# A change to a kernel

A Trainium2 kernel in raw Bass. Each change is traced through the code before it is run; then its result is given, and at the end why.

## The inputs

From the reference program:

~~~python
D_MODEL = 1024
BATCH = 1
SEQ = 256
DEPTH = 1
DEC_BATCH = 1
DEC_SEQ = 1024
PAST_LEN = 512
GRID_W = 64
HEAD_DIM = 64
ATTN_SCALE = HEAD_DIM ** -0.5
EPS = 1e-6
NA_HEADS = 8
NA_WIDTH = NA_HEADS * HEAD_DIM
NA_KH = 8
NA_KW = 16
NA_QCB = 16
NA_KCB = 32
NA_NCB = GRID_W // NA_QCB
WA_Q_HEADS = 8
WA_KV_HEADS = 2
WA_GROUP = WA_Q_HEADS // WA_KV_HEADS
WA_WIDTH = WA_Q_HEADS * HEAD_DIM
WA_KV_WIDTH = WA_KV_HEADS * HEAD_DIM
WINDOW = 128
WA_BLOCK = 128
ROPE_HALF = HEAD_DIM // 2
ROPE_BASE = 10000.0
IN_SPLITS = (NA_WIDTH, NA_WIDTH, NA_WIDTH, NA_WIDTH,
             WA_WIDTH, WA_KV_WIDTH, WA_KV_WIDTH, WA_WIDTH,
             D_MODEL, D_MODEL)
D_IN = 4 * NA_WIDTH + 2 * WA_WIDTH + 2 * WA_KV_WIDTH + 2 * D_MODEL
kernel_name = "hybrid_natten_swa_diffusion_step"
_drawn_inputs = setup_inputs
def setup_inputs(seed: int = 0) -> dict:
    key = jax.random.key(seed)
    ks = jax.random.split(key, 20)
    f32 = jnp.float32
    nrm = lambda k, shp, s: jax.random.normal(k, shp, f32) * s
    return {
        "x_prompt": nrm(ks[0], (BATCH, SEQ, D_MODEL), 1.0),
        "x_sample": nrm(ks[1], (DEC_BATCH, DEC_SEQ, D_MODEL), 1.0),
        "cache_a_k": nrm(ks[2], (DEC_BATCH, DEPTH, PAST_LEN, NA_HEADS, HEAD_DIM), 1.0),
        "cache_a_v": nrm(ks[3], (DEC_BATCH, DEPTH, PAST_LEN, NA_HEADS, HEAD_DIM), 1.0),
        "cache_b_k": nrm(ks[4], (DEC_BATCH, DEPTH, PAST_LEN, WA_KV_HEADS, HEAD_DIM), 1.0),
        "cache_b_v": nrm(ks[5], (DEC_BATCH, DEPTH, PAST_LEN, WA_KV_HEADS, HEAD_DIM), 1.0),
        "c": nrm(ks[6], (DEC_BATCH, D_MODEL), 1.0),
        "c_ctx": nrm(ks[7], (D_MODEL,), 1.0),
        "w_ada": nrm(ks[8], (DEPTH, D_MODEL, 3 * D_MODEL), D_MODEL ** -0.5),
        "b_ada": nrm(ks[9], (DEPTH, 3 * D_MODEL), 0.02),
        "w_in": nrm(ks[10], (DEPTH, D_MODEL, D_IN), D_MODEL ** -0.5),
        "rpb_a": nrm(ks[11], (DEPTH, NA_HEADS, 2 * NA_KH - 1, 2 * NA_KW - 1), 0.1),
        "sink_b": nrm(ks[12], (DEPTH, WA_Q_HEADS), 0.5),
        "w_br_a": nrm(ks[13], (DEPTH, NA_WIDTH, D_MODEL), NA_WIDTH ** -0.5),
        "w_br_b": nrm(ks[14], (DEPTH, WA_WIDTH, D_MODEL), WA_WIDTH ** -0.5),
        "w_out": nrm(ks[15], (DEPTH, D_MODEL, D_MODEL), D_MODEL ** -0.5),
        "final_norm_g": 1.0 + nrm(ks[16], (D_MODEL,), 0.02),
    }
def setup_inputs(seed=0):
    import zlib
    import numpy as np
    out = dict(_drawn_inputs(seed))
    spreads = {}
    factors = {'cache_a_k': 3.364,
     'cache_a_v': 3.015,
     'cache_b_k': 3.808,
     'cache_b_v': 3.406,
     'rpb_a': 64.0,
     'sink_b': 28.856,
     'final_norm_g': 8.197}
    for name, (base, spread) in spreads.items():
        noise = np.random.default_rng([zlib.crc32(name.encode()), seed]).standard_normal(out[name].shape)
        drawn = base * np.exp(spread * noise) if base else spread * noise
        out[name] = __import__('jax').numpy.asarray(drawn.astype(out[name].dtype))
    for name, factor in factors.items():
        out[name] = (out[name] * factor).astype(out[name].dtype)
    return out
~~~

## The kernel

This version passes the check below. Parts that the changes do not touch are left out, as marked.

~~~python
from contextlib import ExitStack
import numpy as np
import concourse.bass as bass
from concourse import mybir
F32 = mybir.dt.float32
F32R = mybir.dt.float32r
ALU = mybir.AluOpType
ACT = mybir.ActivationFunctionType
AX = mybir.AxisListType
P = 128
D = 1024
KD = D // P
LAT, PROMPT = 1024, 256
TOK = LAT + PROMPT
PAST = 512
HD = 64
# ... lines 17 to 28 left out
NB = KR * KC
# ... lines 30 to 34 left out
VH = 10
UNIT = 320
UNITS = TOK // UNIT
GROUPS = [(0, 512), (512, 512), (1024, 256)]
GATE_BLOCKS = 24
GPP = 3
STEPS = 10
CHUNKS = [1, 1] + [4] * 8
CHUNK0 = [sum(CHUNKS[:s]) for s in range(STEPS)]
NCHUNK = sum(CHUNKS)
def split_mm(eng, out, lhs, rhs, n_k):
    for k in range(n_k):
        for i, (a, b) in enumerate(((0, 0), (0, 1), (1, 0))):
            mm = eng.matmul(out, lhs(a, k), rhs(b, k), start=(k == 0 and i == 0), stop=(k == n_k - 1 and i == 2))
    return mm
def front(nc, io, block, left, right, right_later, ident, scol, hm, wv, wkb, wt, wraw, craw, w_in, w_hi, w_lo):
# ... lines 51 to 77 stand in the diff
        sem(n) for n in ("h_done", "hi_done", "lo_done", "wv_hi", "wv_lo", "wk_hi", "wk_lo"))
# ... lines 79 to 92 stand in the diff
        return XG[g][0] * P, XG[g][1] * P
    @block.sync
    def _(sp):
        def load_x(g):
# ... lines 97 to 167 stand in the diff
                for part in range(2):
                    for kv in range(2):
                        sp.dma_start(io["kb_d"][kv, part], kst[kv * HD:(kv + 1) * HD, part, :].bitcast(F32)
# ... lines 171 to 192 stand in the diff
            if i >= 2:
                pe.wait_ge(h_done, i - 1)
            for t in range(XG[g][1]):
                mm = pe.transpose(t_ps[:, i % 2, t * P:(t + 1) * P], x(g)[:, t, k * P:(k + 1) * P], ident[:, :])
            mm.then_inc(xt_done, 1)
        def keys_chunk(g, k):
            t0, n = tokens(g)
            pe.wait_ge(lo_done, g * KD + k + 1)
            for i, (a, b) in enumerate(((0, 0), (0, 1), (1, 0))):
                mm = pe.matmul(k_ps[:, 0:n], wkb[:, a, k * P:(k + 1) * P], hm[:, b, k, t0:t0 + n],
                               start=(k == 0 and i == 0), stop=(k == KD - 1 and i == 2))
# ... lines 204 to 239 stand in the diff
            value_unit(u)
        for j in range(4):
            transposed(KD + 2 * j)
            transposed(KD + 2 * j + 1)
            value_unit(3 + j)
        value_unit(7)
        pe.wait_ge(k_raw, 1)
        for k in range(KD):
            keys_chunk(1, k)
        for j in range(4):
            value_unit(8 + j)
            transposed(2 * KD + 2 * j)
# ... lines 252 to 264 stand in the diff
            n = XG[g][0] + t
            if t == 0:
                act.wait_ge(x_in[g], 16)
            if n > 0:
                act.wait_ge(sq_done, n)
            act.activation(junk[:, :], x(g)[:, t, :], ACT.Square, accum_out=ss[:, n:n + 1]).then_inc(sq_done, 1)
        def root(g):
            t0, n = XG[g]
# ... lines 273 to 278 stand in the diff
            act.wait_ge(xt_done, i + 1)
            if i >= 2:
                act.wait_ge(lo_done, i - 1)
            act.activation(h32[:, i % 2, 0:n], t_ps[:, i % 2, 0:n], ACT.Identity,
                           bias=modf[:, k, stream:stream + 1], scale=modf[:, KD + k, stream:stream + 1]
                           ).then_inc(h_done, 1)
# ... lines 285 to 307 stand in the diff
        act.wait_ge(eps_set, 1)
# ... lines 309 to 327 stand in the diff
        for j in range(4):
            modulate(KD + 2 * j)
            modulate(KD + 2 * j + 1)
            value(3 + j)
        for t in range(XG[2][1]):
            square(2, t)
        root(2)
# ... lines 335 to 343 left out
        for u in range(16, 2 * TT):
            value(u)
    @block.vector
    def _(dve):
        def normalise(g):
            t0, n = XG[g]
            dve.wait_ge(rms_done, g + 1)
            dve.reciprocal(rstd[:, t0:t0 + n], rms[:, t0:t0 + n]).then_inc(rstd_done, 1)
            dve.wait_ge(rstd_done, g + 1)
# ... lines 353 to 358 stand in the diff
            dve.wait_ge(h_done, i + 1)
            dve.tensor_copy(hm[:, 0, k, t0:t0 + n], h32[:, i % 2, 0:n]).then_inc(hi_done, 1)
            dve.wait_ge(hi_done, i + 1)
            dve.tensor_tensor(hm[:, 1, k, t0:t0 + n], h32[:, i % 2, 0:n], hm[:, 0, k, t0:t0 + n].bitcast(F32),
                              ALU.subtract).then_inc(lo_done, 1)
        def keys(g):
            t0, n = tokens(g)
            dve.wait_ge(k_raw, g + 1)
            if g < 2:
                dve.wait_ge(table_in, 32)
                dve.tensor_tensor(rot[:, :], raw[:, :], cos[:, t0:t0 + n], ALU.mult).then_inc(k_cos, 1)
                dve.stream_shuffle(swp[:, :], raw[:, :], SWAP16).then_inc(k_swp, 1)
                dve.wait_ge(k_swp, g + 1)
                dve.tensor_tensor(swp[:, :], swp[:, :], sin[:, t0:t0 + n], ALU.mult).then_inc(k_sin, 1)
                dve.wait_ge(k_sin, g + 1)
                dve.wait_ge(k_cos, g + 1)
                dve.tensor_tensor(rot[:, :], rot[:, :], swp[:, :], ALU.add).then_inc(k_rot, 1)
                dve.wait_ge(k_rot, g + 1)
            else:
                dve.tensor_copy(kout[:, :], rot[:, 0:n]).then_inc(k_copy, 1)
            dve.tensor_copy(kst[:, 0, t0:t0 + n], rot[:, 0:n]).then_inc(k_hi, 1)
            dve.wait_ge(k_hi, g + 1)
# ... lines 381 to 408 stand in the diff
            parts(KD + 2 * j)
            parts(KD + 2 * j + 1)
            value(3 + j)
        keys(0)
        normalise(2)
        value(7)
        keys(1)
        for j in range(4):
            value(8 + j)
            parts(2 * KD + 2 * j)
            parts(2 * KD + 2 * j + 1)
        for u in range(12, 16):
            value(u)
        keys(2)
# ... lines 423 to 429 stand in the diff
    A = branch == "a"
    with ExitStack() as ctx:
        def sb(name, shape, dt=F32):
            return ctx.enter_context(nc.sbuf_tensor(f"{name}_{branch}", shape, dt))
        def ps(name, shape):
            return ctx.enter_context(nc.psum_tensor(f"{name}_{branch}", shape, F32))
        def sem(name):
            return nc.alloc_semaphore(name=f"{name}_{branch}")
        q1 = sb("q1", [P, 2, TOK], F32R)
        q2 = sb("q2", [P, 2, TOK], F32R)
        kk = sb("kk", [P, 2, TOK], F32R)
# ... lines 441 to 447 left out
        ost = sb("ost", [P, TOK])
# ... lines 449 to 460 left out
        else:
            band = sb("band", [P, 3, NB])
            cos, sin = sb("cos", [P, LAT]), sb("sin", [P, LAT])
            raw, swp, rot = sb("raw", [P, 512]), sb("swp", [P, 512]), sb("rot", [P, 512])
# ... lines 465 to 470 left out
        t_ps = ps("t_ps", [P, 2, 512])
# ... lines 472 to 492 left out
        def tile(i, part, k):
            return wt[:, SLOT[i], part, k * P:(k + 1) * P]
# ... lines 495 to 510 left out
        g_out = [sem("g_out0"), sem("g_out1")]
# ... lines 512 to 542 left out
        def _(sp):
            with sp.Fori(0, PAIRS) as p:
# ... lines 545 to 566 left out
                else:
                    kv = p // 2
                    sp.wait_ge(exp_done, p * 2 * STEPS)
                    for h in range(2):
                        for part in range(2):
                            r0 = HD * ((h + part) % 2)
                            sp.dma_start(kk[r0:r0 + HD, h, :].bitcast(F32), io["kb_d"][kv, part]).then_inc(kk_in, 16)
# ... lines 574 to 586 left out
                else:
                    v = io["v_d"][:, bass.ds(kv * 128 + 1024, 128)]
                    sp.dma_start(vw[:, :, :].bitcast(F32), v[0:LAT, :].rearrange("(t p) n -> p t n", p=P)).then_inc(vw_in, 16)
                    sp.dma_start(vp[:, :, :].bitcast(F32), v[LAT:TOK, :].rearrange("(t p) n -> p t n", p=P)).then_inc(vw_in, 16)
# ... lines 591 to 604 left out
        def _(pool):
# ... lines 606 to 612 left out
            with pool.Fori(0, PAIRS) as p:
                def bias(h, ty):
                    n = 3 * h + ty
                    pool.wait_ge(comb_in[n % 2], (p * 3 + n // 2 + 1) * 16)
                    for t in range(2):
# ... lines 618 to 620 left out
                        pool.tensor_tensor(c, rm, c, ALU.subtract).then_inc(comb_t, 1)
                        pool.wait_ge(comb_t, p * 12 + 2 * n + t + 1)
                        pool.tensor_tensor(c, c, cm, ALU.add).then_inc(comb_done, 1)
# ... lines 624 to 627 left out
        def _(pe):
            pe.wait_ge(w_lo, BEFORE)
            with pe.Fori(0, PAIRS) as p:
                pe.wait_ge(exp_done, p * 2 * STEPS)
                def project(n):
# ... lines 633 to 639 left out
                    mm = split_mm(pe, s_ps[:, bank, 0:tn], lambda a, k: tile(i, a, k),
                                  lambda b, k: hm[:, b, k, t0:t0 + tn], KD)
                    mm.then_inc(proj_done, 1)
                def unit(u):
# ... lines 644 to 647 left out
                    mm = split_mm(pe, d_ps[:, 0:UNIT], lambda a, k: tile(i, a, k),
                                  lambda b, k: hm[:, b, k, t0:t0 + UNIT], KD)
                    mm.then_inc(d_done, 1)
# ... lines 651 to 659 left out
                def scores(s):
# ... lines 661 to 670 left out
                    for t in range(2):
                        if s < 2:
                            mm = score(s, t, s_ps[:, 2 * t, 0:PROMPT], lambda h, r: kk[r, h, LAT:TOK])
                            continue
                        score(s, t, s_ps[:, 2 * t + s % 2, :], lambda h, r: kc[r, h, :])
                        if A:
                            j = (s - 2) % 4
                            mm = score(s, t, near_bank(s, t),
                                       lambda h, r: grid(kk[r, h, :], 4 * t, KR, KC0[j], KC))
                        else:
                            w0 = min(max(s - 3, 0), 5) * P
                            mm = score(s, t, near_bank(s, t), lambda h, r: kk[r, h, w0:w0 + NB])
                    mm.then_inc(s_done, 1)
                def transposes(s, c):
# ... lines 685 to 689 left out
                    for b, (kb, t) in enumerate(chunk_blocks(s)[c]):
                        mm = pe.transpose(t_ps[:, n % 2, b * P:(b + 1) * P], probs_block(s, t, kb), ident[:, :])
                    mm.then_inc(t_done, 1)
                def weighted(s, half):
# ... lines 694 to 712 left out
                    for n, (v, b0, c0, nb) in enumerate(work):
                        for part in range(2):
                            mm = pe.matmul(o_ps[:, c0 * P:(c0 + nb) * P], v, pt[:, part, b0 * P:(b0 + nb) * P],
                                           start=(half == 0 and n == 0 and part == 0),
                                           stop=((half == 1 or s < 2) and n == len(work) - 1 and part == 1),
                                           skip_group_check=True)
                    mm.then_inc(pvb_done if half else pva_done, 1)
# ... lines 720 to 744 left out
        def _(act):
# ... lines 746 to 753 left out
            with act.Fori(0, PAIRS) as p:
                def split_caches():
# ... lines 756 to 760 left out
                    act.activation(vc[:, :, :, 0:HD],
                                   craw[:, PAST:PAST + 4 * CH * HD].rearrange("p (b h c) -> p b h c", h=CH, c=HD),
                                   ACT.Copy).then_inc(cvh, 1)
                def projected(n):
# ... lines 765 to 768 left out
                    if A and n < 3:
                        act.activation(tiled(q1[0:HD, 0, tok]), rows(bank[0:HD, :]), ACT.Copy).then_inc(xa, 1)
                        act.wait_ge(xd, p * 9 + 2 * n + 1)
                        act.activation(tiled(q1[0:HD, 1, tok]), rows(bank[HD:P, :]), ACT.Copy).then_inc(xa, 1)
# ... lines 773 to 814 left out
                def gate_out(u):
                    act.wait_ge(g_done, p * GPP * UNITS + u + 1)
                    blk = (p + base) * GPP + u // UNITS
# ... lines 818 to 888 left out
        def _(dve):
# ... lines 890 to 893 left out
            with dve.Fori(0, PAIRS) as p:
# ... lines 895 to 1030 left out
                def add_halves(s):
# ... lines 1032 to 1037 left out
                    elif A:
                        h, j = (s - 2) // 4, (s - 2) % 4
                        dst = grid(ost[HD * h:HD * h + HD, :], 0, ROWS, QC * j, QC)
                        dve.tensor_tensor(dst, o_ps[0:HD, 0:2 * P].rearrange("p (r c) -> p r c", c=QC),
                                          otmp[0:HD, :].rearrange("p (r c) -> p r c", c=QC), ALU.add).then_inc(o_done, 1)
# ... lines 1043 to 1070 left out
def finish(nc, io):
    with ExitStack() as ctx:
        def sb(name, shape, dt=F32):
            return ctx.enter_context(nc.sbuf_tensor(f"{name}_f", shape, dt))
        def sem(name):
            return nc.alloc_semaphore(name=f"{name}_f")
# ... lines 1077 to 1089 left out
        ss, rms, rstd = sb("ss", [P, 2]), sb("rms", [P, 2]), sb("rstd", [P, 2])
        epsc = sb("eps", [P, 1])
        b_ps = ctx.enter_context(nc.psum_tensor("b_ps", [P, 2, 2, 512], F32))
        y_ps = ctx.enter_context(nc.psum_tensor("y_ps", [P, 2, D], F32))
# ... lines 1094 to 1096 left out
        silu_done, og_prod, og_hi, og_lo = (sem(n) for n in ("silu", "og_prod", "og_hi", "og_lo"))
# ... lines 1098 to 1101 left out
        gate_in, gain_in, eps_set = sem("gate_in"), sem("gain_in"), sem("eps_set")
        y_mm, gated, res, sq_done, rms_done, r_done, y_done = (
            sem(n) for n in ("y_mm", "gated", "res", "sq", "rms", "r", "y"))
# ... lines 1105 to 1114 left out
        def wait_split(eng, m):
            if m in DVE_TILES:
                eng.wait_ge(w_lo_dve, DVE_TILES.index(m) + 1)
            else:
                eng.wait_ge(w_lo_pool, POOL_TILES.index(m) + 1)
# ... lines 1120 to 1125 left out
        def _(sp):
# ... lines 1127 to 1152 left out
            def body(i, first, last):
# ... lines 1154 to 1158 left out
                if first:
                    load_w(WT - 2)
                    load_w(WT - 1)
                    sp.dma_start(gain[:, :], io["gain"].to_broadcast([P, D])).then_inc(gain_in, 16)
# ... lines 1163 to 1189 left out
        def _(act):
            def silu(i, n):
                act.wait_ge(oz_in[n % 2], (i * (PIECES // 2) + n // 2 + 1) * 32)
                act.activation(oz[:, n % 2, 1, :, :], oz[:, n % 2, 1, :, :], ACT.Silu).then_inc(silu_done, 1)
            def high(m):
                act.wait_ge(w_in[m % 4], (m // 4 + 1) * 16)
                act.activation(parts(m)[0], raw_w(m), ACT.Copy).then_inc(w_hi, 1)
# ... lines 1197 to 1206 left out
            act.wait_ge(eps_set, 1)
            def body(i, first, last):
                sigmoid(i, 0)
                for j in range(KD):
# ... lines 1211 to 1216 left out
                    act.activation(mg[:, 0, j, :], tp[:, j % 2, 0, :], ACT.Copy).then_inc(mg_hi, 1)
# ... lines 1218 to 1223 left out
                for e in range(2):
                    act.wait_ge(res, i * 4 + 2 * e + 2)
                    act.activation(x[:, e, :], y[:, e, :], ACT.Square, accum_out=ss[:, e:e + 1]).then_inc(sq_done, 1)
# ... lines 1227 to 1233 left out
        def _(pool):
            def og_low(i, n):
                pool.wait_ge(og_hi, i * PIECES + n + 1)
                pool.tensor_tensor(og[:, 1, 2 * n:2 * n + 2, :], oz[:, n % 2, 0, :, :],
                                   og[:, 0, 2 * n:2 * n + 2, :].bitcast(F32), ALU.subtract).then_inc(og_lo, 1)
            def lows(j):
                for m in EXTRA[j]:
                    if m in POOL_TILES:
                        pool.wait_ge(w_hi, m + 1)
                        hi, lo = parts(m)
                        pool.tensor_tensor(lo, raw_w(m), hi.bitcast(F32), ALU.subtract).then_inc(w_lo_pool, 1)
            pool.memset(epsc[:, :], EPS).then_inc(eps_set, 1)
# ... lines 1246 to 1264 left out
        def _(pe):
            def body(i, first, last):
# ... lines 1267 to 1279 left out
                for e in range(2):
                    for n in range(2):
                        if not first:
                            pe.wait_ge(gated, i * 4 + 2 * e + n - 3)
                        for k in range(KD):
# ... lines 1285 to 1288 left out
                            for q, (a, b) in enumerate(((0, 0), (0, 1), (1, 0))):
                                mm = pe.matmul(y_ps[:, e, n * 512:(n + 1) * 512], mg[:, a, k, e * P:(e + 1) * P],
                                               wo[:, b, k, n * 512:(n + 1) * 512],
                                               start=(k == 0 and q == 0), stop=(k == KD - 1 and q == 2))
                        mm.then_inc(y_mm, 1)
            turns(pe, body)
        @block.vector
        def _(dve):
            def gate_o(i, n):
                dve.wait_ge(silu_done, i * PIECES + n + 1)
                dve.tensor_tensor(oz[:, n % 2, 0, :, :], oz[:, n % 2, 0, :, :], oz[:, n % 2, 1, :, :], ALU.mult
# ... lines 1300 to 1304 left out
            def low(m):
                dve.wait_ge(w_hi, m + 1)
                hi, lo = parts(m)
                dve.tensor_tensor(lo, raw_w(m), hi.bitcast(F32), ALU.subtract).then_inc(w_lo_dve, 1)
# ... lines 1309 to 1319 left out
            def body(i, first, last):
                for j in range(KD):
# ... lines 1322 to 1324 left out
                    for br in range(2):
                        dve.wait_ge(b_done[br], i * KD + j + 1)
                        dve.tensor_tensor(tp[:, j % 2, br, :], b_ps[:, j % 2, br, 0:CT], gt[:, j % GSLOTS, br, :], ALU.mult
# ... lines 1328 to 1338 left out
                for e in range(2):
# ... lines 1340 to 1342 left out
                    for n in range(2):
                        half = slice(n * 512, (n + 1) * 512)
                        dve.wait_ge(y_mm, i * 4 + 2 * e + n + 1)
                        dve.tensor_tensor(y[:, e, half], y_ps[:, e, half], gate[:, half], ALU.mult).then_inc(gated, 1)
                        dve.wait_ge(gated, i * 4 + 2 * e + n + 1)
                        dve.tensor_tensor(y[:, e, half], y[:, e, half], x[:, e, half], ALU.add).then_inc(res, 1)
                    dve.wait_ge(rms_done, i * 2 + e + 1)
                    dve.reciprocal(rstd[:, e:e + 1], rms[:, e:e + 1]).then_inc(r_done, 1)
                    dve.wait_ge(r_done, i * 2 + e + 1)
                    dve.scalar_tensor_tensor(out=y[:, e, :], in0=y[:, e, :], scalar=rstd[:, e:e + 1], in1=gain[:, :],
                                             op0=ALU.mult, op1=ALU.mult).then_inc(y_done, 1)
            turns(dve, body)
def build(nc, io):
    w_in, w_hi, w_lo = (nc.alloc_semaphore(name=n) for n in ("w_in", "w_hi", "w_lo"))
    before = nc.snapshot_sems()
    def sb(stack, name, shape, dt=F32, side="left"):
        return stack.enter_context(nc.sbuf_tensor(name, shape, dt, side=side))
    def ps(stack, name, shape):
        return stack.enter_context(nc.psum_tensor(name, shape, F32))
    with ExitStack() as ctx:
        hm = sb(ctx, "h", [P, 2, KD, TOK], F32R)
        ident = sb(ctx, "ident_sb", [P, P])
# ... lines 1365 to 1385 stand in the diff
            later["v_ps"] = ps(first, "v_ps", [P, 4, 512])
            block = first.enter_context(nc.Block())
            front(nc, io, block, left, right, later, ident, small["scol"], hm, wv, wkb, wt, wraw, craw, w_in, w_hi, w_lo)
        pairs(nc, io, hm, ident, wt, wraw, craw, w_in, w_hi, w_lo, "a")
        nc.clear_and_free_semaphores(nc.allocated_since(before))
        nc.all_engine_barrier()
        pairs(nc, io, hm, ident, wt, wraw, craw, w_in, w_hi, w_lo, "b")
    finish(nc, io)
def constants():
    c = {"ident": np.eye(P, dtype=np.float32)}
# ... lines 1396 to 1410 left out
    half = HD // 2
    inv = (np.float32(10000.0) ** (-np.arange(0, half, 2, dtype=np.float32) / np.float32(half))).astype(np.float32)
# ... lines 1413 to 1415 left out
    cos, sin = np.cos(ang).astype(np.float32), np.sin(ang).astype(np.float32)
    c["cos"] = np.tile(np.concatenate([cos, cos], 1).reshape(HD, LAT), (2, 1))
# ... lines 1418 to 1420 left out
def layout(x_prompt, x_sample, cache_a_k, cache_a_v, cache_b_k, cache_b_v, c, c_ctx, w_ada, b_ada, w_in, rpb_a,
# ... lines 1422 to 1426 left out
    a["b_col"] = f(b_ada)[0, :2 * D].reshape(2 * KD, P).T
    a["b_gate"] = f(b_ada)[:, 2 * D:]
    a["w_ada"] = f(w_ada)[0]
    blocks = f(w_in)[0].reshape(KD, P, -1, P).transpose(2, 1, 0, 3).reshape(-1, P, D)
    a["w_q"] = np.concatenate([blocks[0:4], blocks[16:20], np.zeros_like(blocks[0:1])])
    a["w_ka"], a["w_kb"] = np.concatenate([blocks[4:8], np.zeros_like(blocks[0:1])]), blocks[20]
    a["w_gate"] = np.concatenate([blocks[12:16], blocks[22:26], blocks[26:42], np.zeros_like(blocks[0:1])])
    cols = f(w_in)[0].reshape(KD, P, -1).transpose(1, 0, 2)
    a["w_v"] = np.concatenate([cols[:, :, 1024:1536], cols[:, :, 2688:2816]], -1)
    a["w_br"] = np.concatenate([f(w)[0].reshape(4, P, KD, P).transpose(2, 1, 0, 3) for w in (w_br_a, w_br_b)], 2
                               ).reshape(KD, P, D)
    a["w_out"] = f(w_out)[0].reshape(KD, P, D).transpose(1, 0, 2)
# ... lines 1439 to 1447 left out
    a["bias"] = np.stack([np.stack([win[:, :, r0:r0 + KR, off + 16:off + 16 + KC].reshape(NA_HEADS, P, NB)
# ... lines 1449 to 1452 left out
SCRATCH = {"v_d": [TOK, VH * 2 * HD], "kb_d": [2, 2, HD, TOK], "gates_d": [GATE_BLOCKS, P, TOK],
# ... lines 1454 to 1461 left out
    io = {}
# ... lines 1463 to 1465 left out
        io[name] = nc.dram_tensor(name, shape, F32, kind="Internal").ap()
    for name, shape in OUTS.items():
        io[name] = nc.dram_tensor(name, shape, F32, kind="ExternalOutput").ap()
# ... lines 1469 to 1475 left out
~~~

## The check

Each version is built for the chip and then run in the instruction-level simulator with its race detector on. The run must end, and the outputs must be finite and agree with the reference within bounds. A version can fail by a data race, a semaphore race, a deadlock, NaN or inf, wrong values, a read of memory that it has not written, or a refusal by the build. The simulator fills memory that was never written with NaN and refuses most reads of bytes that still belong to an earlier tile.

## Change 1, to the kernel above

~~~diff
--- before.py
+++ after.py
@@ -51,27 +51,32 @@
     def sem(name):
         return nc.alloc_semaphore(name=name)
     ccol, bcol, modf, ss, rms, rstd, epsc = left["ccol"], left["bcol"], left["modf"], left["ss"], left["rms"], left["rstd"], left["epsc"]
-    x1, x2, h32 = left["x1"], left["x2"], left["h32"]
-    wada, x0, vraw = right["wada"], right["x0"], right["vraw"]
+    x1, x2, h32, pick = left["x1"], left["x2"], left["h32"], left["pick"]
+    wada, x0 = right["wada"], right["x0"]
     cos, sin, raw, swp, rot = (right_later[n] for n in ("cos", "sin", "raw", "swp", "rot"))
     kst, vst, vout, kout, gw = (right_later[n] for n in ("kst", "vst", "vout", "kout", "gw"))
     mod_ps, t_ps, k_ps, v_ps = (right_later[n] for n in ("mod_ps", "t_ps", "k_ps", "v_ps"))
     junk = left["junk"]
-    kraw = h32[:, :, :].rearrange("p a b -> p (a b)")
+    modrow = h32[0:2, :, :]
+    gacc = x1[:, 2:4, :]
     grow = sin[0:2, :]
     XG = [(0, 4), (4, 4), (8, 2)]
     CHUNK = [(g, k) for g in range(3) for k in range(KD)]
     TT = TOK // P
     HW = VH * HD // 2
-    GATE_AT = 11
-    TILE_AT = [13, 15, 17]
+    VK = [(0, 3), (3, 3), (6, 2)]
+    UNITS_V = [(t, 0) for t in range(4)] + [(t, 1) for t in range(4)] + [(t, n) for t in range(4, TT) for n in range(2)]
+    TILE_AT = [13, 15, 18]
     TILE_SLOT = [2, 0, 1]
-    small_in, ident_in, kraw_in, eps_set, table_in = (
-        sem(n) for n in ("small_in", "ident_in", "kraw_in", "eps_set", "table_in"))
+    GATE_AT = 9
+    RING = 8
+    SHIFT, KEYS, VALUES0, SCALE, VALUES1 = 0, 8, 9, 12, 20
+    small_in, ident_in, eps_set, pick_set, table_in = (
+        sem(n) for n in ("small_in", "ident_in", "eps_set", "pick_set", "table_in"))
     x_in = [sem(f"x_in{g}") for g in range(3)]
-    ada_in = [sem(f"ada_in{i}") for i in range(8)]
-    vraw_in = [sem(f"vraw_in{i}") for i in range(2)]
-    silu_done, ada_used, mod_ready = (sem(n) for n in ("silu_done", "ada_used", "mod_ready"))
+    ring_in = [sem(f"ring_in{i}") for i in range(RING)]
+    silu_done, ada_used, mod_row, mod_col, mod_ready = (
+        sem(n) for n in ("silu_done", "ada_used", "mod_row", "mod_col", "mod_ready"))
     sq_done, rms_done, rstd_done, xn_done, xt_done = (
         sem(n) for n in ("sq_done", "rms_done", "rstd_done", "xn_done", "xt_done"))
     h_done, hi_done, lo_done, wv_hi, wv_lo, wk_hi, wk_lo = (
@@ -79,14 +84,22 @@
     k_mm, k_raw, k_swp, k_cos, k_sin, k_rot, k_hi, k_lo, k_copy, k_out = (
         sem(n) for n in ("k_mm", "k_raw", "k_swp", "k_cos", "k_sin", "k_rot", "k_hi", "k_lo", "k_copy", "k_out"))
     mm_done, v_hi, v_lo, v_copy, vo_out = (sem(n) for n in ("v_mm", "v_hi", "v_lo", "v_copy", "vo_out"))
-    v_out = [sem(f"v_out{i}") for i in range(2)]
+    v_out = [sem(f"v_out{i}") for i in range(4)]
     wg_in = [sem(f"wg_in{i}") for i in range(2)]
-    gb_in, wg_used, g_row, g_out = sem("gb_in"), sem("wg_used"), sem("g_row"), sem("g_out")
+    gb_in, g_acc, g_mm, g_row, g_out = (sem(n) for n in ("gb_in", "g_acc", "g_mm", "g_row", "g_out"))
     def x(g):
         return (x0, x1, x2)[g]
-    def ada(i):
-        s = i % 8
+    def ring(n):
+        s = n % RING
         return wada[:, s, :] if s < 6 else x2[:, s - 6, :]
+    def ring_wait(eng, n):
+        eng.wait_ge(ring_in[n % RING], 16 * (n // RING + 1))
+    def values_raw(n):
+        k0, nk = VK[n % 3]
+        return ring(VALUES0 + n if n < 3 else VALUES1 + n - 3)[:, 0:nk * HW].rearrange("p (k c) -> p k c", c=HW)
+    def values_split(n, part):
+        k0, nk = VK[n % 3]
+        return wv[:, part, k0:k0 + nk, (n // 3) * HW:(n // 3 + 1) * HW]
     def wgate(kg):
         return (gw, craw)[kg % 2]
     def tokens(g):
@@ -97,71 +110,92 @@
             t0, n = XG[g]
             sp.dma_start(x(g)[:, :, :], io["x"][t0 * P:(t0 + n) * P, :].rearrange("(t p) d -> p t d", p=P)
                          ).then_inc(x_in[g], 16)
-        def load_ada(i):
-            if i >= 8:
-                sp.wait_ge(ada_used, i - 7)
-            k, half = i // 2, i % 2
-            sp.dma_start(ada(i), io["w_ada"][k * P:(k + 1) * P, half * D:(half + 1) * D]).then_inc(ada_in[i % 8], 16)
-        def load_v(k):
-            if k >= 2:
-                sp.wait_ge(wv_lo, k - 1)
-            sp.dma_start(vraw[:, k % 2, :], io["w_v"][:, k, :]).then_inc(vraw_in[k % 2], 16)
+        def load_ada(half, k):
+            n = (SHIFT, SCALE)[half] + k
+            if n >= SCALE and n - RING < KEYS:
+                sp.wait_ge(ada_used, n - RING + 1)
+            elif n >= SCALE and n - RING == KEYS:
+                sp.wait_ge(wk_lo, 1)
+            elif n >= SCALE:
+                sp.wait_ge(wv_lo, n - RING - VALUES0 + 1)
+            sp.dma_start(ring(n), io["w_ada"][k * P:(k + 1) * P, half * D:(half + 1) * D]).then_inc(ring_in[n % RING], 16)
+        def load_keys():
+            sp.wait_ge(ada_used, KEYS - RING + 1)
+            sp.dma_start(ring(KEYS), io["w_kb"]).then_inc(ring_in[KEYS % RING], 16)
+        def load_v(m):
+            n = VALUES0 + m if m < 3 else VALUES1 + m - 3
+            used = n - RING if n < SCALE else KD + n - RING - SCALE
+            sp.wait_ge(ada_used, used + 1)
+            k0, nk = VK[m % 3]
+            sp.dma_start(values_raw(m), io["w_v"][:, k0:k0 + nk, (m // 3) * HW:(m // 3 + 1) * HW]
+                         ).then_inc(ring_in[n % RING], 16)
         def load_gate(kg):
             if kg >= 2:
-                sp.wait_ge(wg_used, kg - 1)
+                sp.wait_ge(g_acc, 2 * (kg - 1))
             sp.dma_start(wgate(kg)[:, :], io["w_ada"][kg * P:(kg + 1) * P, 2 * D:3 * D]).then_inc(wg_in[kg % 2], 16)
         def load_tile(n):
             src = (io["w_gate"][0], io["w_q"][0], io["w_ka"][0])[n]
             if n > 0:
                 sp.wait_ge(w_lo, n)
             sp.dma_start(wraw[:, :], src).then_inc(w_in, 16)
-        def store_v(t):
-            sp.wait_ge(v_lo, 2 * t + 2)
-            sp.dma_start(io["v_d"][t * P:(t + 1) * P, :], vst[:, t % 2, :, :].rearrange("p h c -> p (h c)").bitcast(F32)
-                         ).then_inc(v_out[t % 2], 16)
+        def store_v(u):
+            t, n = UNITS_V[u]
+            if t >= 8:
+                e = t - 8
+                sp.wait_ge(v_copy, 2 * e + n + 1)
+                if n == 0:
+                    sp.dma_start(io["new_av"][e * P:(e + 1) * P, 0:HW], vout[:, e, 0:HW]).then_inc(vo_out, 16)
+                else:
+                    sp.dma_start(io["new_av"][e * P:(e + 1) * P, HW:], vout[:, e, HW:8 * HD]).then_inc(vo_out, 16)
+                    sp.dma_start(io["new_bv"][e * P:(e + 1) * P, :], vout[:, e, 8 * HD:]).then_inc(vo_out, 16)
+            sp.wait_ge(v_lo, u + 1)
+            sp.dma_start(io["v_d"][t * P:(t + 1) * P, n * 2 * HW:(n + 1) * 2 * HW],
+                         vst[:, u % 4, :, :].rearrange("p h c -> p (h c)").bitcast(F32)).then_inc(v_out[u % 4], 16)
         sp.dma_start(ccol[:, :, :], io["c_col"]).then_inc(small_in, 16)
         sp.dma_start(bcol[:, :], io["b_col"]).then_inc(small_in, 16)
-        load_ada(0)
-        load_ada(1)
+        for k in range(4):
+            load_ada(0, k)
+        sp.dma_start(ident[:, :], io["ident"]).then_inc(ident_in, 16)
         load_x(0)
-        sp.dma_start(ident[:, :], io["ident"]).then_inc(ident_in, 16)
-        sp.dma_start(kraw, io["w_kb"]).then_inc(kraw_in, 16)
-        for k in range(1, KD):
-            load_ada(2 * k)
-            load_ada(2 * k + 1)
-            load_v(k - 1)
-        load_v(KD - 1)
+        for k in range(4, KD):
+            load_ada(0, k)
+        load_keys()
+        for m in range(3):
+            load_v(m)
+        for k in range(KD):
+            load_ada(1, k)
         load_x(1)
-        sp.wait_ge(ada_used, 2 * KD)
+        for m in range(3, 6):
+            load_v(m)
+        sp.wait_ge(wv_lo, 6)
         load_x(2)
         sp.dma_start(cos[:, :], io["cos"]).then_inc(table_in, 16)
         sp.dma_start(sin[:, :], io["sin"]).then_inc(table_in, 16)
-        sp.wait_ge(wv_lo, KD)
+        sp.wait_ge(xn_done, XG[1][0])
         load_gate(0)
         load_gate(1)
-        for t in range(6):
-            store_v(t)
+        for u in range(GATE_AT + 2):
+            store_v(u)
         sp.wait_ge(k_sin, 2)
         sp.dma_start(grow, io["b_gate"].to_broadcast([2, D])).then_inc(gb_in, 16)
+        load_gate(2)
         sp.wait_ge(lo_done, len(CHUNK))
         load_tile(0)
-        load_gate(2)
         load_gate(3)
-        store_v(6)
+        store_v(11)
         load_gate(4)
+        store_v(12)
+        load_gate(5)
+        store_v(13)
         load_tile(1)
-        load_gate(5)
-        store_v(7)
         load_gate(6)
+        store_v(14)
+        load_gate(7)
+        store_v(15)
         load_tile(2)
-        load_gate(7)
-        for t in range(8, TT):
-            e = t - 8
-            sp.wait_ge(v_copy, 2 * e + 2)
-            sp.dma_start(io["new_av"][e * P:(e + 1) * P, :], vout[:, e, 0:8 * HD]).then_inc(vo_out, 16)
-            sp.dma_start(io["new_bv"][e * P:(e + 1) * P, :], vout[:, e, 8 * HD:]).then_inc(vo_out, 16)
-            store_v(t)
-            if t == 8:
+        for u in range(16, 2 * TT):
+            store_v(u)
+            if u == 17:
                 sp.wait_ge(k_copy, 1)
                 sp.dma_start(io["new_bk"], kout[:, :]).then_inc(k_out, 16)
                 sp.wait_ge(k_lo, 3)
@@ -171,22 +205,37 @@
                                      ).then_inc(k_out, 16)
         sp.wait_ge(g_row, 1)
         sp.dma_start(io["gate_d"], grow).then_inc(g_out, 16)
-        sp.wait_ge(v_out[0], 16 * TT // 2)
-        sp.wait_ge(v_out[1], 16 * TT // 2)
-        sp.wait_ge(vo_out, 64)
+        for i in range(4):
+            sp.wait_ge(v_out[i], 16 * 2 * TT // 4)
+        sp.wait_ge(vo_out, 96)
         sp.wait_ge(k_out, 80)
         sp.wait_ge(g_out, 16)
     @block.gpsimd
     def _(pool):
         pool.memset(epsc[:, :], EPS).then_inc(eps_set, 1)
-        pool.wait_ge(wk_hi, 1)
-        pool.tensor_tensor(wkb[:, 1, :], kraw, wkb[:, 0, :].bitcast(F32), ALU.subtract).then_inc(wk_lo, 1)
-        for k in range(KD):
-            pool.wait_ge(wv_hi, k + 1)
-            pool.tensor_tensor(wv[:, 1, k, :], vraw[:, k % 2, :], wv[:, 0, k, :].bitcast(F32), ALU.subtract
-                               ).then_inc(wv_lo, 1)
+        pool.memset(pick[:, :], 0.0).then_inc(pick_set, 1)
+        pool.wait_ge(pick_set, 1)
+        pool.memset(pick[:, 0:1], 1.0).then_inc(pick_set, 1)
+        pool.memset(pick[:, 3:4], 1.0).then_inc(pick_set, 1)
     @block.tensor
     def _(pe):
+        def modulation(half, k):
+            ring_wait(pe, (SHIFT, SCALE)[half] + k)
+            for c in range(2):
+                mm = pe.matmul(v_ps[0:2, 2 * half + c, :], scol[:, k, :],
+                               ring((SHIFT, SCALE)[half] + k)[:, c * 512:(c + 1) * 512],
+                               start=(k == 0), stop=(k == KD - 1))
+            mm.then_inc(ada_used, 1)
+        def columns(half):
+            if half == 1:
+                pe.wait_ge(mod_ready, 1)
+            for b in range(KD):
+                if b % 4 == 0:
+                    pe.wait_ge(mod_row, 2 * half + b // 4 + 1)
+                blk = half * KD + b
+                mm = pe.transpose(mod_ps[:, 2 * blk:2 * blk + 2], modrow[:, b // 4, (b % 4) * P:(b % 4 + 1) * P],
+                                  ident[0:2, 0:2])
+            mm.then_inc(mod_col, 1)
         def transposed(i):
             g, k = CHUNK[i]
             pe.wait_ge(xn_done, XG[g][0] + XG[g][1])
@@ -204,36 +253,41 @@
             if k == KD - 1:
                 mm.then_inc(k_mm, 1)
         def value_unit(u):
-            t, n = u // 2, u % 2
+            t, n = UNITS_V[u]
             if u == 0:
-                pe.wait_ge(wv_lo, KD)
+                pe.wait_ge(wv_lo, 3)
+            if u == 4:
+                pe.wait_ge(wv_lo, 6)
             pe.wait_ge(lo_done, KD * (1 if t < 4 else 2 if t < 8 else 3))
             if u >= 4:
                 pe.wait_ge(v_lo, u - 3)
             split_mm(pe, v_ps[:, u % 4, 0:HW], lambda a, k: hm[:, a, k, t * P:(t + 1) * P],
                      lambda b, k: wv[:, b, k, n * HW:(n + 1) * HW], KD).then_inc(mm_done, 1)
-        def gate_chunk(kg):
-            pe.wait_ge(wg_in[kg % 2], 16 * (kg // 2 + 1))
-            if kg == 0:
-                pe.wait_ge(h_done, len(CHUNK))
+        def gate_sum():
+            pe.wait_ge(g_acc, 2 * KD)
+            pe.wait_ge(pick_set, 3)
+            pe.wait_ge(h_done, len(CHUNK))
             for c in range(2):
-                mm = pe.matmul(t_ps[0:2, c, :], scol[:, kg, :], wgate(kg)[:, c * 512:(c + 1) * 512],
-                               start=(kg == 0), stop=(kg == KD - 1))
-            mm.then_inc(wg_used, 1)
+                for s in range(2):
+                    mm = pe.matmul(t_ps[0:2, c, :], pick[:, 2 * s:2 * s + 2], gacc[:, s, c * 512:(c + 1) * 512],
+                                   start=(s == 0), stop=(s == 1))
+            mm.then_inc(g_mm, 1)
         pe.wait_ge(silu_done, 1)
-        for i in range(2 * KD):
-            k, half = i // 2, i % 2
-            pe.wait_ge(ada_in[i % 8], 16 * (i // 8 + 1))
-            for b in range(KD):
-                blk = half * KD + b
-                mm = pe.matmul(mod_ps[:, 2 * blk:2 * blk + 2], ada(i)[:, b * P:(b + 1) * P], scol[:, k, :],
-                               start=(i == 0 and b == 0), stop=(k == KD - 1), skip_group_check=True)
-            mm.then_inc(ada_used, 1)
+        for k in range(KD):
+            modulation(0, k)
         pe.wait_ge(ident_in, 16)
+        for k in range(4):
+            modulation(1, k)
+        columns(0)
+        for k in range(4, KD - 1):
+            modulation(1, k)
+        transposed(0)
+        transposed(1)
+        modulation(1, KD - 1)
+        columns(1)
         pe.wait_ge(wk_lo, 1)
-        transposed(0)
         for k in range(KD):
-            if k + 1 < KD:
+            if 1 <= k < KD - 1:
                 transposed(k + 1)
             keys_chunk(0, k)
         for u in range(3):
@@ -252,13 +306,14 @@
             transposed(2 * KD + 2 * j + 1)
         for u in range(12, 16):
             value_unit(u)
-            gate_chunk(u - 12)
         pe.wait_ge(k_raw, 2)
         for k in range(KD):
             keys_chunk(2, k)
-        for u in range(16, 2 * TT):
-            value_unit(u)
-            gate_chunk(u - 12)
+        value_unit(16)
+        value_unit(17)
+        gate_sum()
+        value_unit(18)
+        value_unit(19)
     @block.scalar
     def _(act):
         def square(g, t):
@@ -273,6 +328,9 @@
             act.wait_ge(sq_done, t0 + n)
             act.activation(rms[:, t0:t0 + n], ss[:, t0:t0 + n], ACT.Sqrt, bias=epsc[:, 0:1], scale=1.0 / D
                            ).then_inc(rms_done, 1)
+        def values_high(m):
+            ring_wait(act, VALUES0 + m if m < 3 else VALUES1 + m - 3)
+            act.activation(values_split(m, 0), values_raw(m), ACT.Copy).then_inc(wv_hi, 1)
         def modulate(i):
             g, k = CHUNK[i]
             n, stream = XG[g][1] * P, int(g == 2)
@@ -285,23 +343,27 @@
         def keys(g):
             n = tokens(g)[1]
             act.wait_ge(k_mm, g + 1)
+            if g == 0:
+                act.wait_ge(wv_lo, 6)
             if g == 1:
                 act.wait_ge(k_swp, 1)
             if g == 2:
                 act.wait_ge(k_lo, 2)
             act.activation((rot if g == 2 else raw)[:, 0:n], k_ps[:, 0:n], ACT.Copy).then_inc(k_raw, 1)
         def value(u):
-            t, n = u // 2, u % 2
+            t, n = UNITS_V[u]
             act.wait_ge(mm_done, u + 1)
-            if n == 0 and t >= 2:
-                act.wait_ge(v_out[t % 2], (t // 2) * 16)
+            if u >= 4:
+                act.wait_ge(v_out[u % 4], (u // 4) * 16)
             if t >= 8:
                 act.activation(vout[:, t - 8, n * HW:(n + 1) * HW], v_ps[:, u % 4, 0:HW], ACT.Copy).then_inc(v_copy, 1)
-            act.activation(vst[:, t % 2, 5 * n:5 * n + 5, 0:HD],
-                           v_ps[:, u % 4, 0:HW].rearrange("p (h c) -> p h c", c=HD), ACT.Copy).then_inc(v_hi, 1)
+            act.activation(vst[:, u % 4, :, 0:HD], v_ps[:, u % 4, 0:HW].rearrange("p (h c) -> p h c", c=HD), ACT.Copy
+                           ).then_inc(v_hi, 1)
             if u in TILE_AT:
                 i = TILE_AT.index(u)
                 act.wait_ge(w_in, 16 * (i + 1))
+                if i == 2:
+                    act.wait_ge(g_mm, 1)
                 act.activation(wt[:, TILE_SLOT[i], 0, :], wraw[:, :], ACT.Copy).then_inc(w_hi, 1)
         act.wait_ge(small_in, 32)
         act.activation(scol[:, :, :], ccol[:, :, :], ACT.Silu).then_inc(silu_done, 1)
@@ -309,19 +371,21 @@
         for t in range(XG[0][1]):
             square(0, t)
         root(0)
-        act.wait_ge(kraw_in, 16)
-        act.activation(wkb[:, 0, :], kraw, ACT.Copy).then_inc(wk_hi, 1)
-        for k in range(KD):
-            act.wait_ge(vraw_in[k % 2], 16 * (k // 2 + 1))
-            act.activation(wv[:, 0, k, :], vraw[:, k % 2, :], ACT.Copy).then_inc(wv_hi, 1)
-        act.wait_ge(wk_lo, 1)
+        ring_wait(act, KEYS)
+        act.activation(wkb[:, 0, :], ring(KEYS), ACT.Copy).then_inc(wk_hi, 1)
+        for m in range(3):
+            values_high(m)
+        act.wait_ge(ada_used, 2 * KD)
+        act.wait_ge(mod_col, 1)
+        act.activation(modrow[:, 0, :], v_ps[0:2, 2, :], ACT.Copy).then_inc(mod_row, 1)
         act.wait_ge(mod_ready, 2)
         for i in range(KD):
             modulate(i)
         for t in range(XG[1][1]):
             square(1, t)
         root(1)
-        act.wait_ge(table_in, 32)
+        for m in range(3, 6):
+            values_high(m)
         keys(0)
         for u in range(3):
             value(u)
@@ -353,6 +417,10 @@
             for t in range(n):
                 dve.tensor_scalar(x(g)[:, t, :], x(g)[:, t, :], rstd[:, t0 + t:t0 + t + 1], None, ALU.mult
                                   ).then_inc(xn_done, 1)
+        def values_low(m):
+            dve.wait_ge(wv_hi, m + 1)
+            dve.tensor_tensor(values_split(m, 1), values_raw(m), values_split(m, 0).bitcast(F32), ALU.subtract
+                              ).then_inc(wv_lo, 1)
         def parts(i):
             g, k = CHUNK[i]
             t0, n = tokens(g)
@@ -381,28 +449,53 @@
             dve.tensor_tensor(kst[:, 1, t0:t0 + n], rot[:, 0:n], kst[:, 0, t0:t0 + n].bitcast(F32), ALU.subtract
                               ).then_inc(k_lo, 1)
         def value(u):
-            t, n = u // 2, u % 2
             dve.wait_ge(v_hi, u + 1)
-            dve.tensor_tensor(vst[:, t % 2, 5 * n:5 * n + 5, HD:], v_ps[:, u % 4, 0:HW].rearrange("p (h c) -> p h c", c=HD),
-                              vst[:, t % 2, 5 * n:5 * n + 5, 0:HD].bitcast(F32), ALU.subtract).then_inc(v_lo, 1)
+            dve.tensor_tensor(vst[:, u % 4, :, HD:], v_ps[:, u % 4, 0:HW].rearrange("p (h c) -> p h c", c=HD),
+                              vst[:, u % 4, :, 0:HD].bitcast(F32), ALU.subtract).then_inc(v_lo, 1)
             if u in TILE_AT:
                 i = TILE_AT.index(u)
                 dve.wait_ge(w_hi, i + 1)
                 dve.tensor_tensor(wt[:, TILE_SLOT[i], 1, :], wraw[:, :], wt[:, TILE_SLOT[i], 0, :].bitcast(F32),
                                   ALU.subtract).then_inc(w_lo, 1)
+            if GATE_AT <= u < GATE_AT + KD:
+                gate_product(u - GATE_AT)
+        def gate_product(kg):
+            dve.wait_ge(wg_in[kg % 2], 16 * (kg // 2 + 1))
+            for s in range(2):
+                if kg == 0:
+                    dve.wait_ge(xt_done, 2 * KD)
+                    dve.tensor_scalar(gacc[:, s, :], wgate(kg)[:, :], scol[:, kg, s:s + 1], None, ALU.mult
+                                      ).then_inc(g_acc, 1)
+                else:
+                    dve.wait_ge(g_acc, 2 * (kg - 1) + s + 1)
+                    dve.scalar_tensor_tensor(out=gacc[:, s, :], in0=wgate(kg)[:, :], scalar=scol[:, kg, s:s + 1],
+                                             in1=gacc[:, s, :], op0=ALU.mult, op1=ALU.add).then_inc(g_acc, 1)
+        mods = mod_ps[:, 0:4 * KD].rearrange("p (b s) -> p b s", s=2)
+        bias = bcol[:, :].rearrange("p (b o) -> p b o", o=1)
         normalise(0)
         dve.wait_ge(small_in, 32)
-        dve.wait_ge(ada_used, 2 * KD)
-        mods = mod_ps[:, 0:4 * KD].rearrange("p (b s) -> p b s", s=2)
-        bias = bcol[:, :].rearrange("p (b o) -> p b o", o=1)
+        dve.wait_ge(ada_used, KD)
+        for c in range(2):
+            dve.tensor_copy(modrow[:, c, :], v_ps[0:2, c, :]).then_inc(mod_row, 1)
+        dve.wait_ge(wk_hi, 1)
+        dve.tensor_tensor(wkb[:, 1, :], ring(KEYS), wkb[:, 0, :].bitcast(F32), ALU.subtract).then_inc(wk_lo, 1)
+        for m in range(3):
+            values_low(m)
+        dve.wait_ge(mod_col, 1)
         dve.tensor_tensor(modf[:, 0:KD, :], mods[:, 0:KD, :], bias[:, 0:KD, :].to_broadcast([P, KD, 2]), ALU.add
                           ).then_inc(mod_ready, 1)
+        dve.wait_ge(ada_used, 2 * KD)
+        dve.wait_ge(mod_row, 3)
+        dve.tensor_copy(modrow[:, 1, :], v_ps[0:2, 3, :]).then_inc(mod_row, 1)
+        dve.wait_ge(mod_col, 2)
         dve.scalar_tensor_tensor(out=modf[:, KD:, :], in0=mods[:, KD:, :], scalar=1.0,
                                  in1=bias[:, KD:, :].to_broadcast([P, KD, 2]), op0=ALU.add, op1=ALU.add
                                  ).then_inc(mod_ready, 1)
         for i in range(KD):
             parts(i)
         normalise(1)
+        for m in range(3, 6):
+            values_low(m)
         for u in range(3):
             value(u)
         for j in range(4):
@@ -423,7 +516,7 @@
         for u in range(16, 2 * TT):
             value(u)
         dve.wait_ge(gb_in, 16)
-        dve.wait_ge(wg_used, KD)
+        dve.wait_ge(g_mm, 1)
         dve.tensor_tensor(grow, t_ps[0:2, :, :].rearrange("p a b -> p (a b)"), grow, ALU.add).then_inc(g_row, 1)
 SWAP16 = [(i + 16) % 32 for i in range(32)]
 def pairs(nc, io, hm, ident, wt, wraw, craw, w_in, w_hi, w_lo, branch):
@@ -1365,21 +1458,20 @@
         with ExitStack() as first:
             small = {n: sb(first, n, shape, side="right") for n, shape in (
                 ("ccol", [P, KD, 2]), ("scol", [P, KD, 2]), ("bcol", [P, 2 * KD]), ("modf", [P, 2 * KD, 2]),
-                ("ss", [P, 12]), ("rms", [P, 12]), ("rstd", [P, 12]), ("epsc", [P, 1]))}
+                ("ss", [P, 12]), ("rms", [P, 12]), ("rstd", [P, 12]), ("epsc", [P, 1]), ("pick", [P, 4]))}
             small["junk"] = sb(first, "junk", [P, D], mybir.dt.bfloat16, "right")
             wv = sb(first, "wv", [P, 2, KD, VH * HD], F32R, "right")
             wkb = sb(first, "wkb", [P, 2, D], F32R, "right")
             with ExitStack() as begin:
                 left = dict(small, x1=sb(begin, "x1", [P, 4, D]), x2=sb(begin, "x2", [P, 2, D]),
                             h32=sb(begin, "h32", [P, 2, 512]))
-                right = dict(wada=sb(begin, "wada", [P, 6, D], side="right"), x0=sb(begin, "x0", [P, 4, D], side="right"),
-                             vraw=sb(begin, "vraw", [P, 2, VH * HD], side="right"))
+                right = dict(wada=sb(begin, "wada", [P, 6, D], side="right"), x0=sb(begin, "x0", [P, 4, D], side="right"))
             wt = sb(ctx, "wt", [P, 3, 2, D], F32R)
             wraw = sb(ctx, "wraw", [P, D])
             craw = sb(ctx, "craw", [P, D])
             later = {n: sb(first, n, shape, dt, "right") for n, shape, dt in (
                 ("cos", [P, LAT], F32), ("sin", [P, LAT], F32), ("raw", [P, 512], F32), ("swp", [P, 512], F32),
-                ("rot", [P, 512], F32), ("kst", [P, 2, TOK], F32R), ("vst", [P, 2, VH, 2 * HD], F32R),
+                ("rot", [P, 512], F32), ("kst", [P, 2, TOK], F32R), ("vst", [P, 4, VH // 2, 2 * HD], F32R),
                 ("vout", [P, 2, VH * HD], F32), ("kout", [P, PROMPT], F32), ("gw", [P, D], F32))}
             for n, shape in (("mod_ps", [P, 512]), ("t_ps", [P, 2, 512]), ("k_ps", [P, 512])):
                 later[n] = ps(first, n, shape)
~~~

### Trace

1. Hunks in diff order.
 - Names: `modrow` aliases h32 partitions 0:2, `gacc` aliases x1[2:4], and kraw and vraw go. New ring of 8 (wada 0-5, x2 0-1), `UNITS_V`, four `v_out`.
 - Sync: new load order, gate weights, half-unit v stores.
 - Pool: builds `pick`; the weight subtractions leave it.
 - PE: row-form `modulation` into v_ps, `columns` transposes into mod_ps, `gate_sum` into t_ps.
 - Act: `values_high`, one modrow copy, new value and key waits.
 - DVE: `values_low`, key low part, modrow copies, `gate_product`.
 - Build: pick added, vraw removed, vst reshaped.

2. Which bytes do the later tensors reuse? On the left, x1 is 0-16384, x2 to 24576, h32 to 28672. Then wt is 0-24576 (slots 0, 1, 2 = x1[0:2], x1[2:4], x2), wraw = h32, and craw lies beyond. On the right, counted from the shared base, wada takes 24576 and x0 takes up to 40960. Later: cos 4096, sin 8192, raw/swp/rot 14336, kst 24576, vst 34816 (4*5*128*4 = 10240, as before), vout 39936, kout 40960, gw 45056. So gw lies just past x0, and its load after only `sp.wait_ge(xn_done, XG[1][0])` touches no live bytes.

3. Space, in bytes: h 81920, ident 512, left 32768, wv 40960, wkb 8192, junk 2048, right 45056, small 484. The sum is 211940 against about 208 KiB, per the Trainium skill's SBUF page. The growth is 16 bytes plus any padding, so it fits.

4. Ring, by hand. SHIFT n=0..7, KEYS n=8 (slot 0), values n=9..11 (slots 1-3), SCALE n=12..19 (slots 4-7, 0-3), values n=20..22 (slots 4-6).
 - n=8 waits ada_used 1. Values m=0,1,2 wait 2,3,4.
 - n=12..15 wait ada_used 5..8. n=16 waits `wk_lo` 1. n=17..19 wait wv_lo 1..3.
 - m=3: used = 8+20-8-12 = 8, wait 9, which is modulation(1,0), the reader of n=12 in slot 4. m=5 waits 11.
 Every load follows its slot's last read, so ring_in thresholds 16, 32, 48 each belong to one load.

5. load_x(2) overwrites x2[1], slot 7, last read as n=15 by modulation(1,3), ada_used 12. Sync directly waited only 11 there. Is the read ordered? It also executes `sp.wait_ge(wv_lo, 6)`. The sixth increment is from DVE's `values_low(5)`, placed after `dve.wait_ge(ada_used, 2 * KD)`, so 16 modulations are finished. The same chain frees slots 4 and 5 for sin and cos. Act's raw, in slot 3, follows `act.wait_ge(wv_lo, 6)`, and kst and rot on DVE follow ada_used 16.

6. Modulation values. `v_ps[0:2, 2*half+c, :]` receives scol[:,k,:] transposed times a 512-wide row: four banks, one group per bank, start at k=0 and stop at k=7. The has_written bits are never shared. The transpose takes [2,128] with ident[0:2,0:2] to [128,2] at columns 2*blk, matching the `(b s)` view of mods. fp32 out in PSUM is legal, and a transpose that clears bits leaves the data in mod_ps.

7. modrow hazards. DVE writes both halves (mod_row 1, 2), and PE transposes after those counts, giving mod_col 1. Act waits mod_col 1 before rewriting half 0 (mod_row 3). DVE waited mod_col 1 before its mods add, then waits mod_row 3 and writes half 1 (4). PE's columns(1) waits mod_ready 1, so DVE's read of the mod_ps bank is over, then mod_row 3 and 4. Act's first h32 write follows `mod_ready` 2, which follows mod_col 2. Act reads v_ps bank 2 while DVE may read bank 3: different banks, no collision. value_unit(0..3) reuse banks 0-3 after PE has observed mod_row 4.

8. Can the start hang? PE runs shift 0-7, then scale 0-3 (loads need ada_used up to 8), then columns(0) (DVE copies need ada_used 8 and normalise(0), fed by x0). DVE does wk_lo and wv_lo 1-3 before waiting mod_col 1. Act's highs precede its ada_used 16 wait. Thus n=16..19 load. transposed(0), (1) need xn_done 4, already produced, and no h_done. modulation(1,7) gives 16, and act, DVE and PE finish columns(1). In the key loop k=1..6 issues transposed 2..7, none missing and none repeated. Closed.

9. Values. wv columns (m//3)*320 for k 0-2, 3-5, 6-7; raw width at most 960 of 1024. Units 0-3 use n=0 behind wv_lo 3; unit 4 on waits 6. From u=8 the list equals (u//2, u%2), so the lo_done limits 8, 16, 24 agree. vst slot u%4 waits (u//4)*16: u=4 needs 16, u=15 needs 48, u=19 needs 64. Final counts are 5*16 = 80 per semaphore; vo_out is 2*3*16 = 96. Output column slices 0:320, 320:512, 512:640 match the tensors.

10. Gate products run at values 9..16. kg=0 waits xt_done 16, the last PE read of x1, so gacc may overwrite x1[2:4]. Act's squares of x1 precede rms_done 2. Each later (kg,s) waits 2*(kg-1)+s+1, exactly the preceding accumulation. A gate load waits 2*(kg-1): kg=2 needs 2, product 0; kg=7 needs 12, product 5.
 Does sync feed them in time? Before gate 2 it stores to u=10 (v_lo 11) and awaits k_sin 2, both earlier than product 2 at u=11. lo_done 24 precedes value(12), which needs gate 3. Gate 4 needs v_lo 12; gate 5 v_lo 13; gate 6 v_lo 14 and w_lo 1; gate 7 v_lo 15. Each is produced before the product that consumes the load.

11. gate_sum. Pool zeroes pick, waits 1, then sets columns 0 and 3; PE waits 3. Pairs (1,0) and (0,1) route sums to rows 0 and 1, and each t_ps bank opens and closes its group before the next. h_done 24 clears act's reads of t_ps. wt slot 1 covers gacc: act waits `g_mm` 1 at u=18, and PE issues gate_sum before value_unit(18), needing g_acc 16 from value(16). No cycle. DVE's final add waits g_mm, and grow is loaded after k_sin 2.

12. Tiles 0 and 1: wt slot 2 over x2 and wraw over h32 both follow lo_done 24; slot 0 over x1[0:2] also does. New operands are SBUF or PSUM on engines allowed there, and Pool touches only SBUF.

13. Weighing: no fault followed from the printed lines. The riskiest new access is load_x(2) over ring slot 7, closed by `sp.wait_ge(wv_lo, 6)` through DVE's earlier ada_used 16 wait; next is gacc under wt slot 1, closed by the g_mm wait. What remains is a builder rule on the two-partition transpose, on which the Trainium skill does not say anything adverse. The forecast is that the version passes.

Verdict before the run: it passes the check (chance of passing: 88 in 100).

### Result

The version passed the check.

## Why change 1 passed

A near version failed with a data race:

~~~text
RaceCondition: Single-core race (core 0)
WRITE(cos) without proper synchronization with prior op WRITE(wada) that updates ring_in5 to 48, but this WRITE only waited on ring_in5 >= 32. Both are SDMA packets (numbered per (queue, engine) ring, over the whole run, in the order their producers registered them): prior is packets on HWDGE queue of SP (qSPDynamicHW) engines 0,1,2,3,4,5,6,7,8,9,10,11,12,13,14,15 (#26 on engine 0); current is packets on HWDGE queue of SP (qSPDynamicHW) engines 0,1,2,3,4,5,6,7,8,9,10,11,12,13,14,15 (#28 on engine 0): same ring (engine 0), but no packet from #26 up to (not including) #28 carries DMB or WB, and  [cut]
[cut]
~~~

From that version to this one:

~~~diff
--- before.py
+++ after.py
@@ -168,9 +168,8 @@
         for m in range(3, 6):
             load_v(m)
-        sp.wait_ge(ada_used, 2 * KD)
+        sp.wait_ge(wv_lo, 6)
+        load_x(2)
         sp.dma_start(cos[:, :], io["cos"]).then_inc(table_in, 16)
         sp.dma_start(sin[:, :], io["sin"]).then_inc(table_in, 16)
-        sp.wait_ge(wv_lo, 6)
-        load_x(2)
         sp.wait_ge(xn_done, XG[1][0])
         load_gate(0)
@@ -229,4 +228,6 @@
             mm.then_inc(ada_used, 1)
         def columns(half):
+            if half == 1:
+                pe.wait_ge(mod_ready, 1)
             for b in range(KD):
                 if b % 4 == 0:
@@ -344,5 +345,5 @@
             act.wait_ge(k_mm, g + 1)
             if g == 0:
-                act.wait_ge(ada_used, 2 * KD)
+                act.wait_ge(wv_lo, 6)
             if g == 1:
                 act.wait_ge(k_swp, 1)
~~~

The risk is reuse of the ring. `wada` slots 4 and 5 last hold n=20 and n=21, the values pieces m=3 and m=4. `sin` and `cos` then take those bytes. `sp.wait_ge(wv_lo, 6)` now stands before `load_x(2)`, `cos` and `sin`. The sixth `wv_lo` comes after `values_high` and `values_low` have used all six pieces, each behind its own `ring_in` count. It therefore orders both the arrival of the pieces and their reads.

The near version issued `cos` after only `sp.wait_ge(ada_used, 2 * KD)`. That counts modulation reads, not value loads. The message fits: the second tenant, n=13, brings `ring_in5` to 32, and n=21 brings it to 48. The `cos` write was covered to 32 and raced the load of n=21. The rule, from the DMA skill page and the message, is that two DMAs on one queue that write the same bytes are not ordered and the second must wait for the first's completion.

`if half == 1: pe.wait_ge(mod_ready, 1)` separates the PE's writes of `mod_ps` from the DVE's read.

On a chip. No chip run of this version is shown, and a pass in the simulator leaves that open.

The trace in hindsight. The forecast was right. Step 5 decided it and quoted the right wait, but for a partly wrong reason.

Step 5, "The same chain frees slots 4 and 5": that chain is `ada_used` 16, which covers n=12 and n=13 there. The last tenants are values n=20 and n=21, freed by `wv_lo` 4 and 5, inside the awaited 6. Step 5 also leaves out slot 6, where `load_x(2)` replaces n=22, freed by `wv_lo` 6.

Step 7, "while DVE may read bank 3": the DVE first waits `mod_row` 3, the Act copy's own increment, so the two reads cannot overlap.

The other counts hold, 211940 bytes included. The result settles step 13's remaining doubt about the two-partition transpose in the builder only.

To carry over. When a staging ring gains a new kind of tenant and its bytes are later reused, list the last tenant of every slot and check that the reuse waits, directly or through a chain of waits, on that tenant's final reader, since a count of another tenant's readers does not by itself cover its load.
